# A change to a kernel

A Trainium2 kernel in raw Bass. Each change is traced through the code before it is run; then its result is given, and at the end why.

## The inputs

From the reference program:

~~~python
D_MODEL = 1024
BATCH = 1
SEQ = 256
DEPTH = 1
CHUNK = 64
Q_BLOCK = 2 * CHUNK
HEAD_DIM = 64
N_FOX_HEADS = 8
N_SB_HEADS = 8
FOX_WIDTH = N_FOX_HEADS * HEAD_DIM
SB_WIDTH = N_SB_HEADS * HEAD_DIM
MIX_WIDTH = FOX_WIDTH + SB_WIDTH
IN_COLS = 3 * FOX_WIDTH + N_FOX_HEADS + 3 * SB_WIDTH
PEER_HEADS = 8
PEER_N_KEYS = 128
PEER_N_EXPERTS = PEER_N_KEYS * PEER_N_KEYS
PEER_TOPK = 16
PEER_D_KEY = 256
PEER_HALF = PEER_D_KEY // 2
PEER_TOKEN_BLOCK = 128
N_MOD = 6
EPS = 1e-6
DEPTH_2 = 2
N_EVEN = (DEPTH_2 + 1) // 2
N_ODD = DEPTH_2 // 2
DIFF_HEADS = 4
DIFF_QK_DIM = 64
DIFF_V_DIM = 2 * DIFF_QK_DIM
ATTN_Q_BLOCK = 128
MOBA_HEADS = 4
MOBA_HEAD_DIM = 128
MOBA_BLOCK = 256
MOBA_TOPK = 3
MOBA_Q_CHUNK = 64
DIFF_QK_W = DIFF_HEADS * 2 * DIFF_QK_DIM
DIFF_V_W = DIFF_HEADS * DIFF_V_DIM
MOBA_W = MOBA_HEADS * MOBA_HEAD_DIM
HY_IN_W = 2 * DIFF_QK_W + DIFF_V_W + 3 * MOBA_W
HY_MIX_W = DIFF_V_W + MOBA_W
GLA_HEADS = 4
GLA_K_W = D_MODEL // 2
GLA_V_W = D_MODEL
GLA_GATE_RANK = 16
def setup_inputs(seed=0):
    out = dict(first_inputs(seed))
    for name, value in second_inputs(seed + 1).items():
        if name != "x":
            out[name + "_2"] = value
    return out
def setup_inputs(seed=0):
    import zlib
    import numpy as np
    out = dict(_drawn_inputs(seed))
    spreads = {}
    factors = {'diff_lambda_2': 4.63, 'diff_subln_2': 8.0, 'gla_b_gate_2': 8.0, 'gla_norm_2': 8.0}
    for name, (base, spread) in spreads.items():
        noise = np.random.default_rng([zlib.crc32(name.encode()), seed]).standard_normal(out[name].shape)
        drawn = base * np.exp(spread * noise) if base else spread * noise
        out[name] = jnp.asarray(drawn.astype(out[name].dtype))
    for name, factor in factors.items():
        out[name] = (out[name] * factor).astype(out[name].dtype)
    return out
~~~

## The kernel

This version passes the check below. Parts that the changes do not touch are left out, as marked.

~~~python
import collections
import itertools
import numpy as np
import concourse.bass as bass
from concourse import mybir
from contextlib import ExitStack
F32 = mybir.dt.float32
F32R = mybir.dt.float32r
I32 = mybir.dt.int32
U32 = mybir.dt.uint32
ALU = mybir.AluOpType
ACT = mybir.ActivationFunctionType
X_AXIS = mybir.AxisListType.X
# ... lines 14 to 42 left out
    def scalar_tensor_tensor(self, *a, **k):
        return lambda e: e.scalar_tensor_tensor(*a, **k)
# ... lines 45 to 48 left out
    def tensor_scalar(self, *a, **k):
        return lambda e: e.tensor_scalar(*a, **k)
    def tensor_tensor(self, *a, **k):
        return lambda e: e.tensor_tensor(*a, **k)
# ... lines 53 to 59 left out
class Queue:
    def __init__(self, sem):
        self.sem, self.n, self.steps, self.seen = sem, 0, [], {}
# ... lines 63 to 65 left out
    def wait(self, *tokens):
        for sem, value in tokens:
            if value > self.seen.get(sem.name, 0):
                self.seen[sem.name] = value
                self.steps.append(lambda e, s=sem, v=value: e.wait_ge(s, v))
    def __call__(self, make, *tokens, ordered=True):
        self.wait(*tokens)
        if ordered:
            self.wait(self.last)
        self.n += 1
        self.steps.append(lambda e, m=make(LATER), s=self.sem: m(e).then_inc(s, 1))
        return self.last
    def plain(self, make):
        self.steps.append(lambda e, m=make(LATER): m(e))
    def dma(self, make, slot, *tokens):
        self.wait(*tokens)
        slot.n += 16
        self.steps.append(lambda e, m=make(LATER), s=slot.sem: m(e).then_inc(s, 16))
        return (slot.sem, slot.n)
    def run(self, e):
        for step in self.steps:
# ... lines 87 to 90 left out
def constants():
# ... lines 92 to 99 left out
    def rotation(n):
        r = np.zeros((128, 128))
        for m in range(128):
            base, i = m - m % n, m % n
# ... lines 104 to 125 left out
        self.index, self.s, self.w, self.hi, self.src = index, s, w, hi, src
        self.lo = lo
        self.arrived, self.ready, self.done, self.before, self.before_w = None, [], None, None, None
def build(nc, A, out, C1, C2):
    ctx = ExitStack()
    with ctx:
        def sb(name, shape, dt=F32):
            return ctx.enter_context(nc.sbuf_tensor(name, shape, dt))
        def sem(name):
            return ctx.enter_context(nc.semaphore(name))
        pe, act, dve, pool, sp = (Queue(sem(n)) for n in ("s_pe", "s_act", "s_dve", "s_pool", "s_sp"))
        with ExitStack() as under:
            WL = [under.enter_context(nc.sbuf_tensor(f"WL{i}", [128, 8, 512], F32R)) for i in range(3)]
        W = [sb(f"W{i}", [128, 8, 512]) for i in range(3)]
# ... lines 140 to 143 left out
        GV = sb("GV", [128, 4, 1024])
        LNV = sb("LNV", [128, 2, 1024])
        K1 = sb("K1", [128, 1168])
        ST = sb("ST", [128, 420])
        EI = sb("EI", [128, 2, 128], I32)
        with ExitStack() as under:
            WL.append(under.enter_context(nc.sbuf_tensor("WL3", [128, 8, 512], F32R)))
        with ExitStack() as under:
            W.append(under.enter_context(nc.sbuf_tensor("W3", [128, 8, 512], F32)))
            WH = [under.enter_context(nc.sbuf_tensor(f"WH{i}", [128, 8, 512], F32R)) for i in range(3)]
            AH = under.enter_context(nc.sbuf_tensor("AH", [128, 2, 8, 256], F32R))
            AL = under.enter_context(nc.sbuf_tensor("AL", [128, 2, 8, 256], F32R))
        EB = sb("EB", [128, 16384])
        BIG = sb("BIG", [128, 8192])
        SC = EB[:, 12288:16384]
        PS = [ctx.enter_context(nc.psum_tensor(f"PS{i}", [128, 512], F32)) for i in range(8)]
        ident, tri, ones, nstri = (K1[:, i * 128:(i + 1) * 128] for i in range(4))
# ... lines 161 to 166 left out
        def fence():
            return (pe.last, act.last, dve.last, pool.last)
        bank_free = [() for _ in range(8)]
        turn = [0]
        def bank():
            b = turn[0] % 4
            turn[0] += 1
            return b
        def mm(o, pairs, *tokens):
            pe.wait(*tokens)
            n = len(pairs)
            for i, (l, r) in enumerate(pairs):
                make = lambda e, o=o, l=l, r=r, a=(i == 0), z=(i == n - 1): e.matmul(o, l, r, start=a, stop=z)
                if i == n - 1:
                    return pe(make, ordered=False)
                pe.plain(make)
        def tr(o, i, *tokens):
            pe.wait(*tokens)
# ... lines 185 to 188 left out
        def wplan(ap, r0, c0, s, h=None):
            src = ap[r0:r0 + 1024, c0:c0 + 512].rearrange("(c p) n -> p c n", p=128)
            t = Tile(len(tiles), s, W[s], WL[s], None if h is None else WH[h], src)
            t.before_w = last_in_w.get(s)
            last_in_w[s] = t
            if h is not None:
                t.before = last_in_wh.get(h)
                last_in_wh[h] = t
            tiles.append(t)
            return t
        ada = {}
        win, wout, wq, hyt = [], [], [], []
# ... lines 201 to 207 stand in the diff
        w_in(1, 1, 1)
        w_in(2, 2, 2)
        w_ada(4, 3)
        w_in(3, 0, 0)
        w_ada(5, 1)
# ... lines 213 to 229 stand in the diff
        def plan_ffn(l):
            up, down = {}, {}
            for g in range(5):
                if g < 4:
                    for j in range(2):
                        up[g, j] = wplan_on(A["ffn_w1_2"][l], 0, 2 * g + j)
                if g > 0:
                    for j in range(2):
                        down[g - 1, j] = wplan_on(A["ffn_w2_2"][l], (g - 1) * 1024, j)
            return up, down
        ffn_tiles = [plan_ffn(0)]
        gla_in = {j: wplan_on(A["gla_w_in_2"], 0, j) for j in (0, 1, 4, 5, 2, 3)}
        gla_out = [wplan_on(A["gla_w_out_2"], 0, j) for j in range(2)]
# ... lines 243 to 245 left out
        w_free = {}
# ... lines 247 to 254 left out
        def wdone(t, *tokens):
            t.done = tokens
            load_on()
        wh_free, wh_held = {}, set()
        def may_split(t):
            return t.arrived is not None and (t.before is None or t.before.done is not None) and t.index not in wh_held
        def split_piece(t, by=None):
            n = len(t.ready)
            k = slice(2 * n, 2 * n + 2)
            free = (t.before.done if t.before is not None else ()) + wh_free.get(t.index, ())
            ta = act(lambda e: e.activation(t.hi[:, k, :], t.w[:, k, :], ACT.Copy), t.arrived, *free, ordered=False)
            t.ready.append((by or dve)(lambda e: e.tensor_tensor(t.lo[:, k, :], t.w[:, k, :], t.hi[:, k, :].bitcast(F32), ALU.subtract),
                                       ta, t.arrived, ordered=False))
        behind = collections.deque()
        def later_split(t, by=None):
            for _ in range(4):
                behind.append((lambda: may_split(t), lambda: split_piece(t, by)))
        def tick(n=1):
            while n and behind and behind[0][0]():
                behind.popleft()[1]()
                n -= 1
        def drain():
            while behind:
                cond, step = behind.popleft()
                assert cond()
                step()
        def take(t):
            while len(t.ready) < 4:
                cond, step = behind.popleft()
# ... lines 284 to 287 left out
        def small(dst, src, *tokens, q=None):
            nslot[0] += 1
            s = Slot(sem(f"s_m{nslot[0]}"))
            return (q or sp).dma(lambda e: e.dma_start(dst, src, allow_slow_non_contiguous=src.ap[-1][0] != 1), s, *tokens)
        def rows(ap, n=128):
            return ap.unsqueeze(0).broadcast_to([n, ap.shape[0]])
        PK = ST[:, 0:111]
        cc, gmix, bsh, bsc = (PK[:, i * 8:(i + 1) * 8] for i in range(4))
        gain_fox, gain_sb, subln, bgc, bf, wf = (PK[:, 32:33], PK[:, 33:34], PK[:, 34:35], PK[:, 35:39], PK[:, 39:47], PK[:, 47:111])
        t_pk = small(PK, A["pk"][:, :], q=act)
# ... lines 298 to 308 left out
        silu_c = ST[:, 112:120]
        ss, r1, tmp2, s4 = ST[:, 121:123], ST[:, 123:125], ST[:, 125:127], ST[:, 127:131]
        shf, scf = ST[:, 132:140], ST[:, 140:148]
        nl, na, nG = (ST[:, 148 + 16 * i:164 + 16 * i].rearrange("p (t h) -> p t h", t=2) for i in range(3))
# ... lines 313 to 315 left out
        ls, lam = ST[:, 380:382], ST[:, 382:383]
# ... lines 317 to 335 left out
        def turn_half(src, t, n, ready, gain=None, b=None):
# ... lines 337 to 352 left out
        def turn_tile(src, t, ready, gain=None):
            return [turn_half(src, t, n, ready[n], None if gain is None else gain[n]) for n in range(2)][-1]
        class Normed:
# ... lines 356 to 365 left out
            def last(self):
                self.xt[1] = turn_tile(self.src[:, 1, :], 1, self.ready[1])
            def mid(self):
                if self.turned:
                    self.xt[0] = turn_tile(self.src[:, 0, :], 0, self.ready[0])
# ... lines 371 to 375 left out
        def dense(o, tile, pairs, *tokens, ks=range(8), start=True, stop=True, xtok=None, mid=None):
            pe.wait(*tokens)
            for k in ks:
# ... lines 379 to 385 stand in the diff
                    make = lambda e, l=l, r=r, a=(start and k == ks[0] and n == 0), z=(stop and end): e.matmul(o, l, r, start=a, stop=z)
                    if end:
                        return pe(make, ordered=False)
                    pe.plain(make)
        def fm_pairs(tile, w):
            return lambda k: parts3((tile.hi[:, k, w], tile.lo[:, k, w]), (XH[:, k, :], XL[:, k, :]))
        def tm_pairs(tile, t, xh=None, xl=None):
            ts = slice(t * 128, (t + 1) * 128)
            xh, xl = (XH, XL) if xh is None else (xh, xl)
            return lambda k: parts3((xh[:, k, ts], xl[:, k, ts]), (tile.hi[:, k, :], tile.lo[:, k, :]))
        def fm_tile(tile, evac, *tokens, xtok=None, hook=None, n=2):
            take(tile)
            for c in range(0, 4, 2):
                b = bank()
                for j in range(2):
                    w = slice((c + j) * 128, (c + j + 1) * 128)
                    tk = dense(PS[b][:, j * 256:(j + 1) * 256], tile, fm_pairs(tile, w), *tokens, *bank_free[b], xtok=xtok)
                    if j == 1:
                        bank_free[b] = evac(b, c, tk)
                    tick(n)
                    if hook:
                        hook()
            wdone(tile, tk)
        def tm_tile(tile, evac, *tokens, hook=None, n=4):
            take(tile)
            for t in range(2):
                b = bank()
                tk = dense(PS[b][:, :], tile, tm_pairs(tile, t), *tokens, *bank_free[b], mid=hook)
                bank_free[b] = evac(b, t, tk)
                tick(n)
                if hook:
                    hook()
            wdone(tile, tk)
# ... lines 419 to 433 left out
        dve(lambda e: e.tensor_scalar(silu_c, silu_c, 1.0, None, ALU.add), act.last, t_pk)
        dve(lambda e: e.reciprocal(silu_c, silu_c))
        dve(lambda e: e.tensor_tensor(silu_c, silu_c, cc, ALU.mult))
        t_cb = dve.last
        def narrow_parts(w, n, i, tw, *tokens):
            hi, lo = (a[:, i, 0:4, :].rearrange("p c (d n) -> p (c d) n", n=128) for a in (AH, AL))
            pool(lambda e: e.memset(hi.bitcast(F32), 0.0), *tokens)
            tz = pool(lambda e: e.memset(lo.bitcast(F32), 0.0))
            w = w.rearrange("p (c n) -> p c n", n=n)
            dve(lambda e: e.tensor_copy(hi[:, :, 0:n], w), tz, tw)
            t = dve(lambda e: e.tensor_tensor(lo[:, :, 0:n], w, hi[:, :, 0:n].bitcast(F32), ALU.subtract))
            return hi, lo, t
        def narrow(b, parts, *tokens):
# ... lines 447 to 453 stand in the diff
                if k == ks[0]:
                    td = dve(lambda e: e.tensor_scalar(acc, tile.w[:, k, :], silu_c[:, k:k + 1], None, ALU.mult), t_cb, tile.arrived, *tokens)
                else:
                    td = dve(lambda e: e.scalar_tensor_tensor(out=acc, in0=tile.w[:, k, :], scalar=silu_c[:, k:k + 1], in1=acc,
                                                              op0=ALU.mult, op1=ALU.add))
            return td
        def ada_columns(n, j):
            tile, b = ada[j], 4 + n
            acc = LNV[:, 1, (n % 2) * 512:(n % 2 + 1) * 512]
            td = accumulate(acc, tile, range(6), *acc_free[n % 2])
# ... lines 464 to 473 left out
            def close():
                dve(lambda e: e.tensor_tensor(o[:, r], PS[b][:, 0:4], bias[:, r], ALU.add), tk)
                t = dve(lambda e: e.tensor_tensor(o[:, r], PS[b][:, 4:8], o[:, r], ALU.add), tk)
                bank_free[b] = (t,)
                return t
# ... lines 479 to 489 left out
        for c in range(0, 8, 2):
            b = bank()
            for j in range(2):
                for t in range(2):
                    tk = tr(PS[b][:, (2 * j + t) * 128:(2 * j + t + 1) * 128], Y[:, t, (c + j) * 128:(c + j + 1) * 128], xn[t], t_k1)
            turned[c] = (b, tk)
        t_turned = pe.last
# ... lines 497 to 503 stand in the diff
                ta = act(lambda e: e.activation(v[:, j, :], ps[:, j, :], ACT.Identity, scale=scf[:, c + j:c + j + 1], bias=shf[:, c + j:c + j + 1]),
                         tk, t_mod, ordered=False)
            bank_free[b] = (ta,)
            th = dve(lambda e: e.tensor_copy(hi, v), ta, ordered=False)
            tl = by(lambda e: e.tensor_tensor(lo, v, hi.bitcast(F32), ALU.subtract), th, ordered=False)
            xtok[c] = xtok[c + 1] = (th, tl)
# ... lines 510 to 529 left out
        xtok = [xtok[k] for k in range(8)]
        t_x_done = [t for k in (0, 2, 4, 6) for t in xtok[k]]
        def ada_rows(j, direct=()):
            kind, half = j // 2, j % 2
            tile = ada[j]
            acc = LNV[:, 1, half * 512:half * 512 + 512]
            o = GV[:, kind - 2, half * 512:half * 512 + 512]
            t = {}
            def some(ks, kp):
                def step():
# ... lines 540 to 558 left out
            def close():
                b = bank()
                tk = mm(PS[b][:, :], [(silu_c[:, k:k + 1].broadcast_to([128, 128]), tile.w[:, k, :]) for k in direct] +
                        [(ones, tile.w[:, 4, :])], t["p"], *bank_free[b])
                wdone(tile, tk)
                td = dve(lambda e: e.tensor_tensor(o, o, PS[b][:, :], ALU.add), tk, t_bg4[kind])
                bank_free[b] = (td,)
                if kind == 4:
                    dve(lambda e: e.scalar_tensor_tensor(out=o, in0=o, scalar=1.0, in1=gffn[:, half * 512:half * 512 + 512],
                                                         op0=ALU.add, op1=ALU.mult), t_gffn)
# ... lines 569 to 571 left out
        QF = BIG[:, 0:2048].rearrange("p (h t) -> p h t", t=256)
        QS = BIG[:, 2048:4096].rearrange("p (h t) -> p h t", t=256)
        KF = BIG[:, 4096:5120].rearrange("p (h t) -> p h t", t=256)
        KS = BIG[:, 5120:6144].rearrange("p (h t) -> p h t", t=256)
        V = BIG[:, 6144:8192].rearrange("p (t d) -> p t d", t=2)
        def forget_gates():
# ... lines 578 to 584 left out
            for t in range(2):
                pe.wait(ta, *bank_free[b])
# ... lines 587 to 597 left out
            yield
            b = bank()
            mm(PS[b][:, 0:8], [(tri, nl[:, 0, :])], t_nl, *bank_free[b])
            tk = mm(PS[b][:, 8:16], [(ones, nl[:, 0, :]), (tri, nl[:, 1, :])])
            t = dve(lambda e: e.tensor_scalar(nG, PS[b][:, 0:16].rearrange("p (t h) -> p t h", t=2), -1.0, None, ALU.mult), tk)
            bank_free[b] = (t,)
            t_gates["nG"] = t
            yield
        t_gates = {}
        t_gffn = small(gffn, rows(A["g_norm_ffn"]))
        t_bg4 = {k: small(GV[:, k - 2, :], rows(A["b_ada"][k * 1024:(k + 1) * 1024])) for k in range(2, 6)}
        def zero_q(Q, *tokens):
            pool(lambda e: e.memset(Q[64:128, 0:8:2, :], 0.0), *tokens)
            return pool(lambda e: e.memset(Q[0:64, 1:8:2, :], 0.0))
        t_zf = zero_q(QF)
        def evac_q(Q, tz, base, scale):
            def f(b, c, tk):
                src = PS[b][:, :].rearrange("p (c t) -> p c t", c=2)
                h = base + 2 * c
                t1 = act(lambda e: e.activation(Q[0:64, h:h + 3:2, :], src[0:64], ACT.Copy, scale=scale), tk, tz, ordered=False)
                t2 = dve(lambda e: e.tensor_scalar(Q[64:128, h + 1:h + 4:2, :], src[64:128], scale, None, ALU.mult), tk, tz, ordered=False)
                return (t1, t2)
            return f
        def evac_copy(dst2):
            def f(b, c, tk):
                d = dst2(c)
                src = PS[b][:, :].rearrange("p (c t) -> p c t", c=2)
                if c:
                    return (act(lambda e: e.activation(d, src, ACT.Copy), tk, ordered=False),)
                return (dve(lambda e: e.tensor_copy(d, src), tk, ordered=False),)
            return f
        def evac_tok(dst):
            def f(b, t, tk):
                d = dst(t)
                if t:
                    return (act(lambda e: e.activation(d, PS[b][:, :], ACT.Copy), tk, ordered=False),)
                return (dve(lambda e: e.tensor_copy(d, PS[b][:, :]), tk, ordered=False),)
            return f
        rows_of = {j: ada_rows(j, () if j < 8 else (6, 7)) for j in range(4, 12)}
        def later_ada(j):
            behind.extend(rows_of[j][0])
        def later_close(j):
# ... lines 640 to 663 stand in the diff
                for m in range(maps):
                    i = h * maps + m
                    b = bank()
                    pe.wait(*tokens, *bank_free[b])
                    for t in range(2):
                        nk = 128 * (t + 1)
                        o = PS[b][:, 128 * t:128 * t + nk]
                        q, k = q_of(i)[:, 128 * t:128 * (t + 1)], k_of(i)[:, 0:nk]
                        if gates:
# ... lines 673 to 718 left out
            def turned(h):
                tk = weights(h)
                L = LB[(h * maps) % NL]
                b = bank()
                for i in range(3):
                    tt = tr(PS[b][:, i * 128:(i + 1) * 128], L[:, i * 128:(i + 1) * 128], tk, *bank_free[b])
                for m in range(maps):
                    lb_free[(h * maps + m) % NL] = (tt, tk)
                q = act if h % 2 else dve
                P = PT[h % NP]
                te = q((lambda e, b=b, P=P: e.activation(P, PS[b][:, 0:384], ACT.Copy)) if h % 2 else
                       (lambda e, b=b, P=P: e.tensor_copy(P, PS[b][:, 0:384])), tt, *pt_free[h % NP], ordered=False)
                bank_free[b] = (te,)
# ... lines 732 to 738 stand in the diff
                pt_free[h % NP] = (tk,)
                return tk
            for i in range(n + 2):
# ... lines 742 to 744 left out
                    turned(i - 1)
                if 0 <= i - 2 < n:
                    done[i - 2] = done["out"] = values(i - 2)
# ... lines 748 to 759 stand in the diff
            tk0 = mm(PS[b][:, 0:256], [(KS[:, h // 2, 0:128], QS[:, h, :])], *t_sb_in, *bank_free[b])
            tk0 = mm(PS[b][:, 256:384], [(KS[:, h // 2, 128:256], QS[:, h, 128:256])])
            za, zb, zc = Z[h % NZ]
            ps = PS[b][:, 0:384]
            act(lambda e: e.activation(za, ps, ACT.Abs), tk0, *free)
            act(lambda e: e.activation(za, za, ACT.Exp, scale=-1.0))
            ta = act(lambda e: e.activation(za, za, ACT.Ln, bias=1.0))
            dve(lambda e: e.scalar_tensor_tensor(out=zb, in0=ps, scalar=0.0, in1=za, op0=ALU.max, op1=ALU.add), ta, *free)
            dd = dve(lambda e: e.scalar_tensor_tensor(out=zc, in0=ps, scalar=0.0, in1=za, op0=ALU.min, op1=ALU.subtract))
            bank_free[b] = (dd,)
            pool(lambda e: e.tensor_tensor(zb[:, 0:128], zb[:, 0:128], maskS, ALU.mult), dd)
            zst[h] = (pool(lambda e: e.tensor_tensor(zb[:, 256:384], zb[:, 256:384], maskS, ALU.mult)), dd)
        def sb_second(h):
            za, zb, zc = Z[h % NZ]
            b = bank()
            pe.wait(*zst[h], *bank_free[b])
            pe.plain(lambda e: e.matmul(PS[b][:, 0:256], nstri, zb[:, 0:256], start=True, stop=False))
            pe.plain(lambda e: e.matmul(PS[b][:, 128:256], nones, zb[:, 256:384], start=False, stop=True))
            tk = mm(PS[b][:, 256:384], [(nstri, zb[:, 256:384])])
            td = dve(lambda e: e.tensor_tensor(zc, zc, PS[b][:, 0:384], ALU.add), tk)
            bank_free[b] = (td,)
            ta = act(lambda e: e.activation(za, zc, ACT.Exp), td)
            pool(lambda e: e.tensor_tensor(za[:, 0:128], za[:, 0:128], maskS, ALU.mult), ta)
            zst[h] = (pool(lambda e: e.tensor_tensor(za[:, 256:384], za[:, 256:384], maskS, ALU.mult)), ta)
# ... lines 784 to 790 stand in the diff
        def stick_breaking():
            for i in range(10):
                if i < 8:
                    sb_first(i)
                if 0 <= i - 1 < 8:
                    sb_second(i - 1)
                if 0 <= i - 2 < 8:
                    fox_done["sb"] = sb_third(i - 2)
# ... lines 799 to 822 stand in the diff
            half = slice(i * 512, (i + 1) * 512)
            gain = (gain_fox, gain_sb)[i]
            tq = {}
            def square(t):
                tw = write(t)
                ps = PS[4 + 2 * i + t]
                tq[t] = act(lambda e: e.activation(ps[:, :], Y[:, t, half], ACT.Square), tw)
            def sums(t):
                td = dve(lambda e: e.tensor_reduce(hs[:, t * 8:t * 8 + 8], PS[4 + 2 * i + t][:, :].rearrange("p (h d) -> p h d", h=8),
                                                   X_AXIS, ALU.add), tq[t])
                bank_free[4 + 2 * i + t] = (td,)
            first, second = rsqrt_steps(hr, hs, ht, 1.0 / 64, 1e-6)
            def scale(t):
                src = Y[:, t, half].rearrange("p (h d) -> p h d", h=8)
                r = hr[:, t * 8:t * 8 + 8].unsqueeze(2).broadcast_to([128, 8, 64])
                td = dve(lambda e: e.tensor_tensor(src, src, r, ALU.mult))
                tq["x", t] = turn_half(Y[:, t, :], t, i, td, gain, 4 + 2 * i + t)
            return [lambda: square(0), lambda: square(1), lambda: sums(0), lambda: (sums(1), first()), second,
                    lambda: scale(0), lambda: scale(1)], tq
        def write_fox(t):
            return dve(lambda e: e.tensor_tensor(
                Y[:, t, 0:512].rearrange("p (h d) -> p h d", h=8), PS[4 + t][:, :].rearrange("p (h d) -> p h d", h=8),
                SMA[:, t:16:2].unsqueeze(2).broadcast_to([128, 8, 64]), ALU.mult), fox_done["out"], t_turned, t_gates["fl"])
        def write_sb(t):
# ... lines 847 to 879 stand in the diff
            td = dve(lambda e: e.tensor_tensor(o, PS[b][:, :], GV[:, 0, c], ALU.mult), tk, sb_x["x", t], fox_x["x", t])
            tx = dve(lambda e: e.tensor_tensor(xo, xo, o, ALU.add))
            act(lambda e: e.activation(o, xo, ACT.Square, accum_out=s4[:, 2 * t + j:2 * t + j + 1]), tx)
            return (td,)
        def stats(t):
            dve(lambda e: e.tensor_tensor(ss[:, t:t + 1], s4[:, 2 * t:2 * t + 1], s4[:, 2 * t + 1:2 * t + 2], ALU.add), act.last)
            def scale():
                for n in range(2):
                    c = slice(n * 512, (n + 1) * 512)
                    dve(lambda e: e.tensor_tensor(Y[:, t, c], X[:, t, c], GV[:, 2, c], ALU.mult))
            rsqrt(r1[:, t:t + 1], ss[:, t:t + 1], tmp2[:, t:t + 1], 1.0 / D, 1e-6, beside=scale)
        def apply(t):
            r = []
            for n in range(2):
                c = slice(n * 512, (n + 1) * 512)
                r.append(dve(lambda e: e.scalar_tensor_tensor(out=Y[:, t, c], in0=Y[:, t, c], scalar=r1[:, t:t + 1],
                                                              in1=GV[:, 1, c], op0=ALU.mult, op1=ALU.add)))
            return r
        norm_x1 = Normed(piece, stats, apply, Y)
        groups = {}
        for t in range(2):
# ... lines 901 to 915 stand in the diff
                if (j, t) == (0, 1):
                    take(wq[0])
                if (j, t) != (1, 1):
                    norm_x1.give(j, b, t, tk)
        t_wout = tk
        S = [BIG[:, 4096 + t * 2048:4096 + (t + 1) * 2048].rearrange("p (h k) -> p h k", h=16) for t in range(2)]
# ... lines 922 to 935 left out
        QT = [EB[:, 1024:2048], GVf[:, 1024:2048], GVf[:, 2048:3072], GVf[:, 1024:2048]]
        QT = [q.rearrange("p (h t) -> p h t", t=256) for q in QT]
        t_scores = {}
        def score(t, j, tq):
# ... lines 940 to 946 stand in the diff
            t_scores[t, j] = ts
            return tk
        def first_query(t, xt):
            b = bank()
            tk = dense(PS[b][:, :], wq[0], tm_pairs(wq[0], t), *xt, *bank_free[b])
            if t:
                wdone(wq[0], tk)
            ta = act(lambda e: e.activation(STG[t], PS[b][:, :], ACT.Copy), tk, t_wout, ordered=False)
            bank_free[b] = (ta,)
            b = bank()
            for i in range(4):
                tk = tr(PS[b][:, i * 128:(i + 1) * 128], STG[t][:, i * 128:(i + 1) * 128], ta, *bank_free[b])
            tq = act(lambda e: e.activation(QT[0][:, :, t * 128:(t + 1) * 128], PS[b][:, :].rearrange("p (c t) -> p c t", c=4), ACT.Copy),
                     tk, t_wout, ordered=False)
# ... lines 961 to 969 left out
        def choose(t, h0, n):
# ... lines 971 to 990 left out
            for F, s in ((fa, 0), (fb, 1)):
                yield lambda F=F: dve(lambda e: e.tensor_tensor(eq, F.unsqueeze(2).broadcast_to([128, m, 16]),
                                                                iota16.unsqueeze(1).broadcast_to([128, m, 16]), ALU.is_equal))
                yield lambda s=s: dve(lambda e: e.tensor_tensor(
                    eq4, eq4, hf[:, :, s, :].unsqueeze(2).broadcast_to([128, n, 16, 16]), ALU.mult))
                yield lambda F=F: dve(lambda e: e.tensor_reduce(F, eq, X_AXIS, ALU.add))
# ... lines 997 to 1003 left out
        def gates(t, h0, h1):
# ... lines 1005 to 1008 left out
            st = {}
# ... lines 1010 to 1025 left out
        for step in choose(0, 0, 1):
            step()
        tk1 = first_query(1, t_xt)
        def query_groups(j):
            tile = wq[j]
            st = {}
            def group(n):
# ... lines 1033 to 1040 left out
                if n % 2:
                    src = PS[b][:, :].rearrange("p (c t) -> p c t", c=2)
                    st["q"] = act(lambda e: e.activation(QT[j][:, c:c + 2, :], src, ACT.Copy), tk, *q_free, ordered=False)
                    bank_free[b] = (st["q"],)
                if n == 3:
                    wdone(tile, tk)
                    for t in range(2):
                        st["s"] = score(t, j, st["q"])
                    q_done[j] = st["s"]
            q_free = (q_done[1],) if j == 3 else (*t_xt, *q_dve)
            return [lambda n=n: group(n) for n in range(4)]
        q_done = {}
# ... lines 1053 to 1060 stand in the diff
            yield from choose(0, 1, 1)
            yield from gates(0, 1, 2)
            for t in range(2):
# ... lines 1064 to 1093 stand in the diff
        def gelu(s, td):
            g = slice(s - GRP + 1, s + 1)
            return act(lambda e: e.activation(acts[:, g], dots[:, g], ACT.Gelu), td)
        def gate_of(s, ta):
# ... lines 1098 to 1100 left out
            for i in range(s - GRP + 1, s + 1):
                gated[i] = td
        def up(s):
            t, j = s // 128, s % 128
# ... lines 1105 to 1111 stand in the diff
                if n:
                    tk = pe(make, ordered=False)
# ... lines 1114 to 1120 stand in the diff
            cs = [slice(n * 512, (n + 1) * 512) for n in range(2)]
            s1, q1, m1 = ss[:, t:t + 1], r1[:, t:t + 1], tmp2[:, t:t + 1]
            def add(n):
                c = cs[n]
                o, xo = Y[:, t, c], X[:, t, c]
                td = dve(lambda e: e.tensor_tensor(o, PS[4 + 2 * t + n][:, :], GV[:, 3, c], ALU.mult), tk)
                bank_free[4 + 2 * t + n] = (td,)
                td = dve(lambda e: e.tensor_tensor(xo, xo, o, ALU.add))
                act(lambda e: e.activation(o, xo, ACT.Square, accum_out=s4[:, 2 * t + n:2 * t + n + 1]), td)
                t_sq.append(act.last)
            t_sq = []
            yield add(0)
# ... lines 1133 to 1149 left out
        for s in range(total + LAG):
            if s < total:
# ... lines 1152 to 1157 left out
                for _ in range(3 if s < 32 else 2):
                    step = next(choice, None)
                    if step:
                        step()
                    elif not chosen:
# ... lines 1163 to 1165 left out
                        t_k2 = small(K2, C2[:, :], *f, q_done[3])
                        t_lam = small(GVf[:, 2304:2560], rows(A["diff_lambda_2"].rearrange("a b -> (a b)"), 128), q_done[3])
                next(fin, None)
                if s % GRP == GRP - 1:
                    while (s // 128, s % 128 // 16) not in gate_made:
                        next(choice)()
                    gate_of(s, ta)
            while nu < total and nu <= s - LAG + 1 and nu in gated:
                tk = up(nu)
# ... lines 1175 to 1198 stand in the diff
        for _ in range(2):
            next(fin)
            split_piece(hyt[1])
        first_v = []
        for i in range(2):
            b = bank()
            first_v.append((b, dense(PS[b][:, :], hyt[i], tm_pairs(hyt[i], 0), t_fin[0], *bank_free[b])))
        for _ in fin:
            pass
        t_xt = (t_fin[0], t_fin[1])
        for i, (b, tk) in enumerate(first_v):
            bank_free[b] = (act(lambda e: e.activation(V[:, 0, i * 512:(i + 1) * 512], PS[b][:, :], ACT.Copy), tk, ordered=False),)
# ... lines 1211 to 1271 left out
        diff = attention(4, lambda i: QD[:, i, :], lambda i: KD[:, i // 2, :],
                         lambda h, t: V[:, t, h * 128:(h + 1) * 128], 128, 4, 0.125, [buf(i) for i in range(6)], [buf(i) for i in range(6, 9)],
                         maps=2, lam=lam, tokens=t_proj, done=diff_done)
# ... lines 1275 to 1284 left out
        tq = []
# ... lines 1286 to 1305 left out
        wh_free[up_first.index] = (diff_done["out"], moba_done["out"])
# ... lines 1307 to 1311 left out
        def layer_norm(g, bvec, out=None, last=False):
# ... lines 1313 to 1315 left out
            st = ST[:, 384:408]
# ... lines 1317 to 1348 left out
        def ffn(l, t_xt, norm, beside=None):
# ... lines 1350 to 1354 left out
            for g in range(5):
# ... lines 1356 to 1372 left out
                if g > 0:
                    q = g - 1
                    pair = [down[q, j] for j in range(2)]
                    for i in range(4):
                        j, t = (i % 2, i // 2) if q == 3 else (i // 2, i % 2)
                        tile, b = take(pair[j]), 4 + 2 * j + t
                        tk = dense(PS[b][:, :], tile, tm_pairs(tile, t, AH[:, q % 2, :, :], AL[:, q % 2, :, :]),
                                   *at_ready[q], *bank_free[b], start=(q == 0), stop=(q == 3),
                                   mid=norm.mid if q == 3 and i == 3 else None)
# ... lines 1382 to 1412 left out
        tk = narrow(b, wg_parts[0], *t_xt)
        ta = act(lambda e: e.activation(GL, PS[b][0:16, 0:256], ACT.Copy), tk)
        bank_free[b] = (ta,)
# ... lines 1416 to 1446 left out
        def levels():
            order = [7, 0, 1, 2, 3, 4, 5, 6]
# ... lines 1449 to 1504 left out
        e_free = [f, f]
        after = []
# ... lines 1507 to 1537 left out
        for _ in lv:
# ... lines 1539 to 1574 left out
        sp.wait(*t_out)
        block = ctx.enter_context(nc.Block())
        @block.sync
        def _(e):
            sp.run(e)
        @block.tensor
        def _(e):
            pe.run(e)
        @block.scalar
        def _(e):
            act.run(e)
        @block.vector
        def _(e):
            dve.run(e)
        @block.gpsimd
        def _(e):
# ... lines 1591 to 1624 left out
~~~

## The check

Each version is built for the chip and then run in the instruction-level simulator with its race detector on. The run must end, and the outputs must be finite and agree with the reference within bounds. A version can fail by a data race, a semaphore race, a deadlock, NaN or inf, wrong values, a read of memory that it has not written, or a refusal by the build. The simulator fills memory that was never written with NaN and refuses most reads of bytes that still belong to an earlier tile. The race detector takes semaphore waits and drains, with what follows from them, as order. Queue order serves between TensorE's matmuls and transposes, except in the row-tile case below; on another engine it does not order a compute instruction's write after an earlier compute instruction's read, whatever the distance. It also counts as data races, when nothing orders them, two engines on one PSUM bank and 32-partition quadrant, reads included; two matmuls from different row tiles of one tiling mode into one bank and quadrant; and two Pool instructions in which different Q7 cores both read or both write the same 16 partitions, the cores being counted from each operand's start partition. A wait on an engine's compute instruction covers its earlier compute instructions. Most reads of SBUF or PSUM bytes last written under another tensor's name are refused, padding included.

## Change 1, to the kernel above

~~~diff
--- before.py
+++ after.py
@@ -201,7 +201,7 @@
         for j, s in zip((0, 2, 1, 3), (0, 1, 2, 3)):
             ada[j] = wplan(A["w_ada"], 0, j * 512, s)
         def w_in(n, s, h):
-            win.append(wplan(A["w_in"], 0, (0, 512, 1024, 1544, 2056, 2568)[n], s, h))
+            win.append(wplan(A["w_in"], 0, (1544, 2056, 2568, 0, 512, 1024)[n], s, h))
         def w_ada(j, s):
             ada[j] = wplan(A["w_ada"], 0, j * 512, s)
         w_in(0, 0, 0)
@@ -213,17 +213,20 @@
         w_in(4, 2, 1)
         w_ada(6, 3)
         w_in(5, 0, 0)
-        for j, s in ((7, 1), (8, 2), (9, 3), (10, 0), (11, 1)):
-            w_ada(j, s)
-        for j, s, h in ((0, 2, 1), (1, 3, 0)):
-            wout.append(wplan(A["w_out"], 0, j * 512, s, h))
-        for j, s, h in ((0, 0, 2), (1, 1, 1), (2, 2, 2), (3, 0, 1)):
-            wq.append(wplan(A["w_query"], 0, j * 512, s, h))
+        w_ada(7, 1)
+        wout.append(wplan(A["w_out"], 0, 0, 2, 1))
+        wout.append(wplan(A["w_out"], 0, 512, 3, 0))
+        w_ada(8, 0)
+        w_ada(9, 1)
+        for j, sl, h in ((0, 0, 2), (1, 2, 1), (2, 1, 1), (3, 0, 1)):
+            wq.append(wplan(A["w_query"], 0, j * 512, sl, h))
+        w_ada(10, 2)
+        w_ada(11, 1)
         first_block_tiles = len(tiles)
         last_in_wh.clear()
-        for j, s, h in ((2, 1, 0), (5, 2, 2), (0, 0, 1), (1, 3, 0), (3, 1, 2), (4, 2, 1)):
+        for j, s, h in ((2, 0, 1), (5, 2, 0), (0, 1, 2), (1, 3, 1), (3, 0, 0), (4, 2, 2)):
             hyt.append(wplan(A["hy_w_in_2"], 0, j * 512, s, h))
-        later_w, later_h = itertools.cycle((0, 3, 1, 2)), itertools.cycle((0, 1, 2))
+        later_w, later_h = itertools.cycle((1, 3, 0, 2)), itertools.cycle((1, 0, 2))
         def wplan_on(ap, r0, j):
             return wplan(ap, r0, j * 512, next(later_w), next(later_h))
         hy_out = [wplan_on(A["hy_w_out_2"], 0, j) for j in range(2)]
@@ -379,7 +382,7 @@
                 pe.wait(tile.ready[k // 2])
                 if xtok is not None:
                     pe.wait(*xtok[k])
-                if mid is not None and k == 4:
+                if mid is not None and k == ks[len(ks) // 2]:
                     mid()
                 for n, (l, r) in enumerate(pairs(k)):
                     end = k == ks[-1] and n == 2
@@ -447,7 +450,7 @@
             hi, lo, t = parts
             return mm(PS[b][:, 0:256], [x for k in range(8) for x in parts3((hi[:, k, :], lo[:, k, :]), (XH[:, k, :], XL[:, k, :]))],
                       t, *tokens, *bank_free[b])
-        wf_parts = narrow_parts(wf, 8, 1, t_pk)
+        wf_parts = narrow_parts(wf, 8, 0, t_pk)
         acc_free = [(), ()]
         def accumulate(acc, tile, ks, *tokens):
             for k in ks:
@@ -497,7 +500,7 @@
         xtok = {}
         def put_x(c, by):
             b, tk = turned[c]
-            v = BIG[:, 4096 + c * 256:4608 + c * 256].rearrange("p (c t) -> p c t", c=2)
+            v = BIG[:, 6144 + c * 256:6656 + c * 256].rearrange("p (c t) -> p c t", c=2)
             hi, lo = XH[:, c:c + 2, :], XL[:, c:c + 2, :]
             ps = PS[b][:, :].rearrange("p (c t) -> p c t", c=2)
             for j in range(2):
@@ -640,24 +643,26 @@
             behind.append(rows_of[j][1])
         gate = forget_gates()
         later_split(win[1])
-        fm_tile(win[0], evac_q(QF, t_zf, 0, 0.125), xtok=xtok)
-        t_zs = zero_q(QS, next(gate))
+        t_zs = zero_q(QS, t_turned)
+        fm_tile(win[0], evac_q(QS, t_zs, 0, 0.125), xtok=xtok)
+        t_zf = zero_q(QF, next(gate))
         later_split(win[2])
         later_ada(4)
-        fm_tile(win[1], evac_copy(lambda c: KF[:, c:c + 2, :]))
+        fm_tile(win[1], evac_copy(lambda c: KS[:, c:c + 2, :]))
         next(gate)
         later_split(win[3])
         later_close(4)
         next(gate)
-        tm_tile(win[2], evac_tok(lambda t: V[:, t, 0:512]), hook=lambda: next(gate, None))
+        tm_tile(win[2], evac_tok(lambda t: V[:, t, 512:1024]), hook=lambda: next(gate, None))
         for _ in gate:
             pass
-        t_fox_in = (act.last, dve.last)
-        def attention(heads, q_of, k_of, v_of, vw, out_bank, scale, LB, PT, maps=1, gates=False, lam=None, tokens=(), base=0, done=None):
+        t_sb_in = (act.last, dve.last, pool.last, *win[2].done)
+        def attention(heads, q_of, k_of, v_of, vw, out_bank, scale, LB, PT, maps=1, gates=False, lam=None, tokens=(), base=0, done=None,
+                      taken=None, values_in=lambda: ()):
             NL, NP = len(LB), len(PT)
             MX, SM = (a[:, base:] for a in (MXA, SMA))
-            lb_free = [() for _ in range(NL)]
-            pt_free = [() for _ in range(NP)]
+            lb_free = [taken() if taken else () for _ in range(NL)]
+            pt_free = [taken() if taken else () for _ in range(NP)]
             n = heads
             state = {}
             def scores(h):
@@ -732,7 +737,7 @@
                 state[("pt", h)] = te
             def values(h):
                 P = PT[h % NP]
-                mm(PS[out_bank][:, h * vw:(h + 1) * vw], [(P[:, 0:128], v_of(h, 0))], state[("pt", h)],
+                mm(PS[out_bank][:, h * vw:(h + 1) * vw], [(P[:, 0:128], v_of(h, 0))], state[("pt", h)], *values_in(),
                    *bank_free[out_bank], *bank_free[out_bank + 1])
                 tk = mm(PS[out_bank + 1][:, h * vw:(h + 1) * vw],
                         [(P[:, 128:256], v_of(h, 0)), (P[:, 256:384], v_of(h, 1))])
@@ -748,12 +753,10 @@
                 yield
         fox_done = {}
         buf = lambda i: SC[:, i * 384:(i + 1) * 384]
-        fox = attention(8, lambda i: QF[:, i, :], lambda i: KF[:, i // 2, :],
-                        lambda h, t: V[:, t, h * 64:(h + 1) * 64], 64, 4, 1.0, [buf(i) for i in range(6)], [buf(i) for i in range(6, 9)],
-                        gates=True, tokens=(*t_fox_in, t_gates["nG"], *win[2].done), done=fox_done)
         NZ = 3
-        Z = [[buf(i) for i in b] for b in ((2, 3, 4), (5, 8, 9), (0, 1, 6))]
+        Z = [[buf(3 * i + j) for j in range(3)] for i in range(NZ)]
         zst = {}
+        z_free = [() for _ in range(NZ)]
         def sb_first(h):
             b = bank()
             free = z_free[h % NZ]
@@ -784,7 +787,7 @@
         def sb_third(h):
             za = Z[h % NZ][0]
             v = lambda t: V[:, t, 512 + h * 64:512 + (h + 1) * 64]
-            mm(PS[6][:, h * 64:(h + 1) * 64], [(za[:, 0:128], v(0))], *zst[h], *t_vs, *bank_free[6], *bank_free[7])
+            mm(PS[6][:, h * 64:(h + 1) * 64], [(za[:, 0:128], v(0))], *zst[h], *bank_free[6], *bank_free[7])
             tk = mm(PS[7][:, h * 64:(h + 1) * 64], [(za[:, 128:256], v(0)), (za[:, 256:384], v(1))])
             z_free[h % NZ] = (tk,)
             return tk
@@ -799,24 +802,24 @@
                 yield
         later_ada(5)
         later_split(win[4])
-        step_fox = lambda: next(fox, None)
-        fm_tile(win[3], evac_q(QS, t_zs, 0, 0.125), hook=step_fox)
+        sbk = stick_breaking()
+        step_sb = lambda: next(sbk, None)
+        fm_tile(win[3], evac_q(QF, t_zf, 0, 0.125), hook=step_sb)
         later_ada(6)
         later_close(5)
         later_split(win[5])
-        fm_tile(win[4], evac_copy(lambda c: KS[:, c:c + 2, :]), hook=step_fox)
-        t_sb_in = (act.last, dve.last, pool.last)
+        fm_tile(win[4], evac_copy(lambda c: KF[:, c:c + 2, :]), hook=step_sb)
+        fox = attention(8, lambda i: QF[:, i, :], lambda i: KF[:, i // 2, :],
+                        lambda h, t: V[:, t, h * 64:(h + 1) * 64], 64, 4, 1.0,
+                        [*(buf(i) for i in (6, 7, 8, 9)), buf(0), buf(1)], [buf(i) for i in (2, 3, 4)],
+                        gates=True, tokens=(act.last, dve.last, t_gates["nG"]), done=fox_done, taken=lambda: (fox_done["sb"],),
+                        values_in=lambda: t_vf)
         later_close(6)
         later_ada(7)
-        sbk = stick_breaking()
-        hooks = [step_fox, step_fox, lambda: next(sbk), lambda: next(sbk)]
-        def step_both():
-            hooks.pop(0)()
-            if len(hooks) == 2:
-                z_free[:] = [(fox_done[5],), (fox_done[6],), (fox_done[7],)]
-        z_free = [(), (), ()]
-        tm_tile(win[5], evac_tok(lambda t: V[:, t, 512:1024]), hook=step_both)
-        t_vs = (act.last, dve.last)
+        later_split(wout[0])
+        hooks = [step_sb, step_sb, lambda: next(fox), lambda: next(fox)]
+        tm_tile(win[5], evac_tok(lambda t: V[:, t, 0:512]), hook=lambda: hooks.pop(0)(), n=5)
+        t_vf = (act.last, dve.last)
         def norm_half(i, write):
             h16 = slice(16 * i, 16 * i + 16)
             hs, hr, ht = (a[:, h16] for a in (hs_, hr_, ht_))
@@ -847,33 +850,27 @@
             if t:
                 return act(lambda e: e.activation(Y[:, t, 512:1024], PS[6 + t][:, :], ACT.Copy), fox_done["sb"], t_turned)
             return dve(lambda e: e.tensor_copy(Y[:, t, 512:1024], PS[6 + t][:, :]), fox_done["sb"], t_turned)
-        fox_steps, fox_x = norm_half(0, write_fox)
-        always = lambda: True
-        steps = collections.deque(fox_steps)
+        sb_steps, sb_x = norm_half(1, write_sb)
+        steps = collections.deque(sb_steps)
         later_close(7)
+        later_split(wout[1])
         later_ada(8)
         later_ada(9)
         later_close(8)
         later_close(9)
-        for j in range(2):
-            later_split(wout[j])
-        later_ada(10)
-        later_ada(11)
-        later_close(10)
-        later_close(11)
-        for _ in sbk:
+        for _ in fox:
             if steps:
                 steps.popleft()()
             tick(2)
         while steps:
             steps.popleft()()
-        sb_steps, sb_x = norm_half(1, write_sb)
-        t_sb_out = fence()
-        for step in sb_steps[:4]:
+        fox_steps, fox_x = norm_half(0, write_fox)
+        t_att = fence()
+        for step in fox_steps[:4]:
             step()
         drain()
         SKT = BIG[:, 2048:4096].rearrange("p (h d) -> p h d", h=16)
-        t_keys = small(BIG[:, 2048:4096], A["sub_keys_t"][:, :], *t_sb_out, q=act)
+        t_keys = small(BIG[:, 2048:4096], A["sub_keys_t"][:, :], *t_att, q=act)
         def piece(j, b, t, tk):
             c = slice(j * 512, (j + 1) * 512)
             o, xo = Y[:, t, c], X[:, t, c]
@@ -901,15 +898,15 @@
             for j in range(2):
                 b = bank()
                 groups[j, t] = b
-                dense(PS[b][:, :], wout[j], tm_pairs(wout[j], t), fox_x["x", t], *bank_free[b], ks=range(4), stop=False)
-        for step in sb_steps[4:]:
+                dense(PS[b][:, :], wout[j], tm_pairs(wout[j], t), sb_x["x", t], *bank_free[b], ks=range(4, 8), stop=False)
+        for step in fox_steps[4:]:
             step()
-        wh_free[wq[0].index] = (*t_sb_out, sb_x["x", 1])
+        wh_free[wq[0].index] = t_att
         later_split(wq[0])
         for t in range(2):
             for j in range(2):
                 b = groups[j, t]
-                tk = dense(PS[b][:, :], wout[j], tm_pairs(wout[j], t), sb_x["x", t], ks=range(4, 8), start=False,
+                tk = dense(PS[b][:, :], wout[j], tm_pairs(wout[j], t), fox_x["x", t], ks=range(4), start=False,
                            mid=norm_x1.mid if (j, t) == (1, 1) else None)
                 if t == 1:
                     wdone(wout[j], tk)
@@ -940,7 +937,7 @@
             b = bank()
             for i in range(4):
                 tk = mm(PS[b][:, i * 128:(i + 1) * 128], [(QT[j][:, i, t * 128:(t + 1) * 128], SKT[:, j * 4 + i, :])],
-                        tq, t_keys, *t_sb_out, *bank_free[b])
+                        tq, t_keys, *t_att, *bank_free[b])
             ts = act(lambda e: e.activation(
                 BIG[:, 4096 + t * 2048 + j * 512:4096 + t * 2048 + (j + 1) * 512], PS[b][:, :], ACT.Copy), tk, ordered=False)
             bank_free[b] = (ts,)
@@ -1053,8 +1050,8 @@
         q_dve = (dve.last,)
         for step in query_groups(1):
             step()
-        later_split(wq[2], pool)
-        later_split(wq[3], pool)
+        later_split(wq[2])
+        later_split(wq[3])
         queries = [*query_groups(2), *query_groups(3)]
         def choices():
             yield from gates(0, 0, 1)
@@ -1064,30 +1061,53 @@
                 for j in range(1 - t, 4):
                     yield from choose(t, 2 * j, 2)
                     yield from gates(t, 2 * j, 2 * j + 2)
+                if t == 0:
+                    for j in (10, 11):
+                        yield from late_rows(j)
+        def late_rows(j):
+            tile, half = ada[j], j % 2
+            acc = BIG[:, 3072 + half * 512:3584 + half * 512]
+            o = GV[:, 3, half * 512:half * 512 + 512]
+            yield lambda: dve(lambda e: e.tensor_scalar(acc, tile.w[:, 0, :], silu_c[:, 0:1], None, ALU.mult), tile.arrived, q_done[3])
+            for k in range(1, 8):
+                yield lambda k=k: dve(lambda e: e.scalar_tensor_tensor(out=acc, in0=tile.w[:, k, :], scalar=silu_c[:, k:k + 1], in1=acc,
+                                                                       op0=ALU.mult, op1=ALU.add))
+            st = {}
+            def close():
+                b = bank()
+                st["b"], st["t"] = b, mm(PS[b][:, :], [(ones, acc)], dve.last, *bank_free[b])
+                wdone(tile, st["t"])
+            yield close
+            def add():
+                bank_free[st["b"]] = (dve(lambda e: e.tensor_tensor(o, o, PS[st["b"]][:, :], ALU.add), st["t"], t_bg4[5]),)
+            yield add
         choice = choices()
         NB = 8
-        order = [2, 3, 0, 1, 6, 7, 4, 5]
+        order = [2, 3, 6, 7, 0, 1, 4, 5]
+        SIX = 18
         EBUF = [EB[:, i * 2048:(i + 1) * 2048] for i in order]
         es = [Slot(sem(f"s_e{i}")) for i in range(NB)]
-        e_free = {0: (t_wout,), 1: (t_wout,), 2: (tk1,), 3: (tk1,)}
+        e_free = {0: (t_wout,), 1: (t_wout,), 2: wq[0].done, 3: wq[0].done, 4: (tk1,), 5: (tk1,)}
+        def at(s):
+            return s % 6 if s < SIX else (6 + s - SIX) % NB
         dots = BIG[:, 0:256]
         acts = BIG[:, 256:512]
         NDG = 8
         DG = [BIG[:, 1024 + i * 128:1152 + i * 128] for i in range(NDG)]
         dg_free = [() for _ in range(NDG)]
-        act.wait(*t_sb_out)
-        dve.wait(*t_sb_out)
+        act.wait(*t_att)
+        dve.wait(*t_att)
         GRP, LAG = 2, 3
         total = 256
         landed, gated = {}, {}
         def gather(s):
             t, j = s // 128, s % 128
-            i = s % NB
+            i = at(s)
             landed[s] = pool.dma(lambda e: e.indirect_dma_start(
                 out=EBUF[i], out_offset=None, in_=A["experts"][:, :],
                 in_offset=bass.IndirectOffsetOnAxis(ap=EI[:, t, j:j + 1], axis=0)), es[i], *e_free[i], t_e[t, j // 16])
         def dot(s):
-            u = EBUF[s % NB][:, 0:1024]
+            u = EBUF[at(s)][:, 0:1024]
             return dve(lambda e: e.tensor_tensor_reduce(
                 out=u, in0=u, in1=Y[:, s // 128, :], scale=1.0, scalar=0.0,
                 op0=ALU.mult, op1=ALU.add, accum_out=dots[:, s:s + 1]), landed[s], ordered=False)
@@ -1105,7 +1125,7 @@
             i = s % NDG
             tg = act(lambda e: e.activation(DG[i], ident, ACT.Copy, scale=acts[:, s:s + 1]), *dg_free[i], gated[s], ordered=False)
             pe.wait(tg, landed[s], *bank_free[4 + 2 * t], *bank_free[5 + 2 * t])
-            u = EBUF[s % NB]
+            u = EBUF[at(s)]
             for n in range(2):
                 make = lambda e: e.matmul(PS[4 + 2 * t + n][:, :], DG[i], u[:, 1024 + n * 512:1536 + n * 512],
                                           start=(j == 0), stop=(j == 127))
@@ -1114,7 +1134,7 @@
                 else:
                     pe.plain(make)
             dg_free[i] = (tk,)
-            e_free[s % NB] = (tk,)
+            e_free[at(s)] = (tk,)
             return tk
         gfin = BIG[:, 2048:3072]
         def finish(t, tk):
@@ -1175,24 +1195,24 @@
                 nu += 1
                 if nu == 128:
                     fin = finish(0, tk)
-            if s < 8:
-                for _ in range(1 if s < 4 else 2):
-                    if queries:
-                        queries.pop(0)()
-                        tick(2)
-                if s == 3:
-                    e_free[4] = e_free[5] = wq[2].done
-                if s == 5:
+            if queries:
+                queries.pop(0)()
+                tick(2)
+                if not queries:
+                    assert s < SIX
                     e_free[6] = e_free[7] = wq[3].done
                     t_gf = small(gfin, rows(A["g_final"]), q_done[3])
             if total - 4 <= s < total:
-                wh_free[hyt[0].index] = e_free[1]
-                split_piece(hyt[0])
+                wh_free[hyt[0].index] = e_free[at(251)]
+                if s < 255:
+                    split_piece(hyt[0])
         assert nu == total and chosen and not queries
         held[0] = None
-        wh_free.update({hyt[1].index: e_free[5], hyt[2].index: e_free[7]})
-        w_free[hyt[3].index] = e_free[3]
+        wh_free.update({hyt[1].index: e_free[at(253)], hyt[2].index: e_free[at(255)]})
+        w_free[hyt[3].index] = e_free[at(249)]
         load_on()
+        while len(hyt[0].ready) < 4:
+            split_piece(hyt[0])
         split_piece(hyt[1])
         split_piece(hyt[1])
         fin = finish(1, tk)
~~~

### Trace

1. Hunks in order.
 - Tile plan: win columns are reordered (SB first), wout keeps its slots but is loaded earlier, some wq/ada slots in W and WH are moved, and the hyt slots and the later cycles change.
 - dense: mid fires at the middle of ks.
 - wf_parts: index 1 becomes 0 in AH/AL.
 - put_x: v moves from BIG 4096.. to BIG 6144...
 - Projections: QS/KS/V[512:1024] come first; `t_zs = zero_q(QS, t_turned)` is added, and `t_zf = zero_q(QF, next(gate))`.
 - attention gains `taken` and `values_in`; Z becomes buffers 0 to 8; fox LB becomes 6,7,8,9,0,1 and PT 2,3,4.
 - sb_third loses t_vs; stick breaking runs before fox; norm halves and the wout k halves swap.
 - score waits on t_att; the pool splits become dve splits.
 - late_rows for ada 10, 11 in BIG 3072:4096.
 - Expert slots: order, at(s), e_free, and the hyt handover.

2. Layout. WL3 is released before W3, and W3, WH0-2, AH, AL are released before EB and BIG. EB is 16384 floats = W3 + WH0 + WH1 + WH2, 4096 each. AH has 2*8*256 = 4096 floats and equals BIG 0:4096; AL equals BIG 4096:8192. SC equals WH2.

3. Tile plan. The last h=2 tile before wq[0] is absent from the win/wout lines, so WH2 serves SC until t_att; wh_free[wq[0].index] = t_att, a fence made after fox was fully issued. That closes WH2. wout[0] takes WH1 and wout[1] WH0, each behind the earlier tile's done through t.before.

4. Dense middle. ks=range(8) gives ks[4]=4; range(4) gives ks[2]=2; range(4,8) gives 6. norm_x1.mid is now called in range(4) at k=2, where k == 4 would never have matched. Consistent.

5. sb schedule. fm_tile calls its hook four times (c=0,2; j=0,1). Two tiles give 8 steps, and the first two hooks of win[5] give 10, which is range(10). Step 9 issues sb_third(7) and sets fox_done["sb"]. Hooks 3 and 4 start fox at i=0 and 1. values(0) comes at i=2, after t_vf is assigned. Names are bound in time.

6. Do the fox buffers collide with Z? Heads 6, 7, 5 are the last in Z[0], Z[1], Z[2]. sb_third(7) waits zst[7], hence the Pool mask, the ACT exp that read zc, and the DVE add. Every lb_free and pt_free starts with that PE token. sb_third reads V[512:1024], and t_sb_in holds act.last and dve.last after that evacuation; sb_first waited on it. Closed.

7. Moved v. c=0 gives BIG 6144:6656, c=6 gives 7680:8192. V is written later by win[2]'s evacuation. wf lo now occupies AL[:,0,0:4] = BIG 4096:5120, so v had to leave 4096; KS at 5120:6144 does not meet it. KF is written at win[4], after the gate has read the parts.

8. wf hi now occupies AH[:,0,0:4,:] = BIG 0:1024. QF is BIG 0:2048, so heads 0 to 3 of QF share these bytes. Who else writes QF before the gate? The unchanged lines between t_bg4 and evac_q hold `t_zf = zero_q(QF)`. No hunk removes it: the offset is +3 both at the put_x hunk (497 to 500) and at the projection hunk (640 to 643). The later `t_zf = zero_q(QF, next(gate))` is a second zeroing, not a replacement.

9. What does the early one touch? `pool(lambda e: e.memset(Q[64:128, 0:8:2, :], 0.0), *tokens)` with no tokens: partitions 64-127 of heads 0, 2 (BIG 0:256, 512:768), then partitions 0-63 of heads 1, 3 (256:512, 768:1024). Before the change wf hi stood in BIG 2048:3072, disjoint from QF, and the QS zeroing waited on next(gate). Now these bytes hold the copied forget weights: each 128-column chunk carries n=8 live columns and zeros.

10. Is anything ordering it? The DVE copy waits for tz, but the early memset waits only on pool.last. If a put_x with by=pool precedes it, Pool has waited on a later DVE token, which orders it after the DVE writes; the `by` choice is in left-out lines. That leaves the reader. narrow's matmuls read hi in forget_gates, first stepped by next(gate) after fm_tile(win[0]).

11. Does PE wait for the memset before that read? narrow waits on the DVE token t of wf_parts, its extra tokens, and bank_free[b]. The evacuations of win[0] wait t_zs, a later Pool token, but they run on ACT/DVE; the next bank after fm_tile's two has its older bank_free. The token list given to narrow for wf is in left-out lines. On the printed lines no Pool token after the memset reaches PE, so the memset and the matmul read are unordered. Were they ordered, the matmul would read AH bytes last written as BIG, which is also refused.

12. Remaining places: late_rows acc BIG 3072:4096 overlaps SKT; the first write waits q_done[3], PE's last score. Closed. Slots: at(250)=6, at(251)=7, at(253)=1, at(255)=3, at(249)=5; order gives slots 6,7 = WH1 (hyt[0]), 0,1 = WH0, 2,3 = WH2, 4,5 = W3. All match.

13. Early hyt[0] piece at s=252: e_free[7] is then up(243)'s token, since up(251) comes at s=253. Piece 0 writes WH1 0:1024, the u half of slot 6. ACT already waited on the dots of 250 and 251 for gelu. Piece 1 at s=253 covers the other half and has up(251). Closed.

14. Weighing: the surviving QF zeroing over the forget weights is certain to damage them. It should show first as an unordered Pool write against PE's read (or the DVE write); a refusal for stale ownership is the second candidate, and wrong values would follow otherwise.

Verdict before the run: it fails with a data race (chance of passing: 6 in 100).

### Result

The version failed with a data race.

~~~text
RaceCondition: Single-core race (core 0)
READ(AH) without proper synchronization with prior op WRITE(BIG) which is Pool instruction #10, but this READ is only synchronized with Pool instructions through #9.
Prior Instruction I-12384 :  PL Memset wait:S[s_pool]>=4 out=[dt.float32@BIG_set+524288:[[8192, 64], [512, 4], [1, 256]]] mode=Const constant=0  update:S[s_pool]++1
Current Instruction I-422 :  PE Matmult wait:S[s_act]>=12 out=[dt.float32@PS2_set:[[512, 128], [1, 256]]] in=[dt.float32r@XH_set:[[2048, 128], [1, 256]], dt.float32r@AH_set:[[4096, 128], [1, 128]]] start_tensor_calc=True stop_tensor_calc=False tile_size=(128, 128) tile_position=(0, 0) 
~~~

## Trying a fix

Steps 8 to 11 found it. The Pool write of the message, BIG_set+524288 over 64 partitions, is the `Q[64:128, 0:8:2, :]` memset of the token-less `t_zf = zero_q(QF)`; the PE read of AH is narrow's first hi chunk. The later zeroing behind `next(gate)` makes that early line redundant.

~~~diff
--- before.py
+++ after.py
@@ -613,5 +613,4 @@
             pool(lambda e: e.memset(Q[64:128, 0:8:2, :], 0.0), *tokens)
             return pool(lambda e: e.memset(Q[0:64, 1:8:2, :], 0.0))
-        t_zf = zero_q(QF)
         def evac_q(Q, tz, base, scale):
             def f(b, c, tk):
~~~

Without the early line neither of its two memsets touches BIG 0:1024 while the forget weights stand there. QF is still zeroed by `zero_q(QF, next(gate))` before `evac_q(QF, t_zf, 0, 0.125)` takes the name, and nothing printed uses `t_zf` earlier. Pool loses two increments, which its counter follows by itself. The gate token likely covers all of narrow's reads, as it did for QS. The main risk is a later fault in the new slots or buffers that this one hid. Chance of passing: 80 in 100.

The patched version passed the check.

The run confirms that the early `t_zf = zero_q(QF)` was the fault and that the rest of the change passes the check with it gone; the patched version was not run on a chip. The patch cures the fault: QF is still zeroed behind `next(gate)`. It gives up the early zeroing, which that later call repeats, and no part of the change. The moved slots and buffers passed together; no run tested one alone.

## Why change 1 failed

Two names for the same bytes need an order between engines: a write through one must be ordered against a read through the other. The check's rules and the aliased layout supply that. In the starting kernel `wf` had index 1, which put its hi part in BIG 2048:3072, outside QF, and the QS zeroing waited on `next(gate)`. A chip can be harmed too: engines run unsynchronised, and a memset between the DVE copy and the matmul zeroes live weights.

The trace in hindsight. The forecast was right, with the right cause. Step 8 decided it: it found the early `t_zf = zero_q(QF)`, which is printed in the kernel above `evac_q` but in no hunk of the diff, and used the +3 offset to show that it stays. Steps 9 and 11 supplied the bytes and the missing PE wait.

One overstatement: step 14 says the zeroing is "certain to damage them"; only the missing order is certain, because a memset landing after the read spares the weights. Steps 10 and 11 rested on left-out lines for `by` and for the tokens given to `narrow`; the message settles that PE reaches Pool only through #9. Step 3 is false where it says that no `win` or `wout` tile takes WH2: `w_in(2, 2, 2)` puts `win[2]` there. SC may be used before `t_att` because `t_sb_in` holds `*win[2].done` and the first score matmuls wait on it, so the step's conclusion stands.

The slot arithmetic of steps 12 and 13 recounts correctly, and the patched version keeps those lines.

To carry over. When a scratch operand moves to another index of an aliased buffer, list every writer of the new bytes, early initialising memsets outside the diff included. Then find what orders each one either before the operand's own write or after its last read. A write ordered between the two still destroys the operand.
